# A change to a kernel

A Trainium2 kernel in raw Bass. Each change is traced through the code before it is run; then its result is given, and at the end why.

## The inputs

From the reference program:

~~~python
D_MODEL = 1024
BATCH = 1
SEQ = 256
DEPTH = 2
CHUNK = 64
N_MEM = 256
EPS = 1e-6
MASK_VALUE = -1e30
D_MIX = D_MODEL
HG_HEADS = 4
HG_DIM = D_MIX // 4 // HG_HEADS
D_A = HG_HEADS * HG_DIM
D_B = D_MIX // 4
CONV_W = 3
CONV_GROUPS = 4
D_C = D_MIX - D_A - D_B
MLA_HEADS = 8
MLA_V = D_C // MLA_HEADS
MLA_NOPE = 64
MLA_ROPE = 32
Q_LORA = D_MODEL // 4
KV_LORA = D_MODEL // 8
ROPE_THETA = 10000.0
Q_BLOCK = 128
SPLIT_SIZES = (D_A, D_A, D_A, D_A, D_B, D_B, D_B, Q_LORA, KV_LORA, MLA_ROPE)
D_IN = 4 * D_A + 3 * D_B + Q_LORA + KV_LORA + MLA_ROPE
XA_HEADS = 4
XA_DIM = D_MODEL // XA_HEADS
N_GROUPS = 4
EXPERTS_PER_GROUP = 8
N_EXPERTS = N_GROUPS * EXPERTS_PER_GROUP
TOP_K = 2
D_EXPERT = D_MODEL // 4
kernel_name = 'hybrid_chunk_causal_block'
~~~

The reference program's inputs, by name, type and shape:

~~~text
x: float32 [1, 256, 1024]
mem: float32 [1, 256, 1024]
positions: int32 [1, 256]
norm_mix: float32 [2, 1024]
w_in: float32 [2, 1024, 2208]
hgrn_lower_bounds: float32 [2, 256]
hgrn_norm: float32 [2, 64]
conv_w: float32 [2, 3, 256]
conv_norm: float32 [2, 256]
mla_q_norm: float32 [2, 256]
mla_w_uq: float32 [2, 256, 768]
mla_kv_norm: float32 [2, 128]
mla_w_ukv: float32 [2, 128, 1024]
mla_out_norm: float32 [2, 512]
w_out: float32 [2, 1024, 1024]
norm_cross: float32 [2, 1024]
norm_mem: float32 [2, 1024]
xa_wq: float32 [2, 1024, 1024]
xa_wk: float32 [2, 1024, 1024]
xa_wv: float32 [2, 1024, 1024]
xa_wo: float32 [2, 1024, 1024]
norm_ffn: float32 [2, 1024]
router_group_w: float32 [2, 1024, 4]
router_group_b: float32 [2, 4]
router_expert_w: float32 [2, 4, 1024, 8]
router_expert_b: float32 [2, 4, 8]
expert_w_gate: float32 [2, 32, 1024, 256]
expert_w_up: float32 [2, 32, 1024, 256]
expert_w_down: float32 [2, 32, 256, 1024]
final_norm: float32 [1024]
~~~

## The kernel

This version passes the check below. Parts that the changes do not touch are left out, as marked.

~~~python
from contextlib import ExitStack
import numpy as np
import concourse.bass as bass
from concourse import mybir
# ... lines 5 to 10 stand in the diff
P = 128
L = 2
S = 256
D = 1024
T = S // P
KC = D // P
CHUNK = 64
EPS = 1e-6
DIN = 2208
HD = 64
MH, NOPE, ROPE, MV = 8, 64, 32, 64
QK = NOPE + ROPE
QROWS = NOPE + 2 * ROPE
KV_COLS = 128 + 2 * ROPE
# ... lines 25 to 30 stand in the diff
RING = 6
UNIT = 4096
LEVELS = 5
# ... lines 34 to 53 left out
    chunks = {"uq": 2, "ukv": 1}.get(name, KC)
    return chunks * (n1 - n0)
UNIT_AT = [0]
# ... lines 57 to 59 left out
UNITS_PER_QUAD = 6
STEP_UNITS = QUADS_PER_STEP * UNITS_PER_QUAD
DRAIN = 6
# ... lines 63 to 66 left out
MOE_STEPS = NE // QUAD // QUADS_PER_STEP
# ... lines 68 to 83 left out
    for at, unit in enumerate(units_in_use_order(lay)):
# ... lines 85 to 104 left out
    return next(n for n, use in enumerate(EARLY_USES) if use[:2] == (lay, k))
# ... lines 106 to 117 left out
RING_ORDER, LATER_ROUNDS_AT = [(0, name) for name in FIRST_KEYS_VALUES + OTHERS], []
for _lay in range(L):
    RING_ORDER += expert_ring_units(_lay, range(DRAIN))
    LATER_ROUNDS_AT.append(len(RING_ORDER))
    RING_ORDER += expert_ring_units(_lay, range(DRAIN, QUADS))
    if _lay == 0:
        RING_ORDER += [(1, name) for name in NEXT_BEHIND_LAYER + OTHERS]
# ... lines 125 to 131 stand in the diff
TABLE_W = _at
PARAMS = {}
_at = 0
for _name, _w in [("gains", 4 * KC), ("g_hgrn", 1), ("g_conv", 2), ("g_lat", 3), ("g_out", 4), ("w_conv", 6), ("lb_raw", 2)]:
    PARAMS[_name] = (_at, _w)
# ... lines 137 to 142 stand in the diff
    def put(name, value):
        a, w = TABLES[name]
        t[:, a:a + w] = value
# ... lines 146 to 154 stand in the diff
    freq = np.float32(10000.0) ** (-np.arange(half, dtype=np.float32) * np.float32(2.0) / np.float32(ROPE))
    put("invfreq", freq[i % half][:, None])
# ... lines 157 to 169 left out
LAYER_JOBS = [("mix_xt0", "V", 0), ("mix_xt1", "V", 1), ("mix_xt2", "V", 2), ("mix_xt3", "V", 0),
# ... lines 171 to 179 left out
              ("out0", "V", 7), ("out1", "V", 0), ("out2", "V", 1), ("cross_xt0", "V", 5), ("cross_xt1", "V", 6), ("out3", "V", 2),
              ("xq0", "A", 3), ("xq1", "A", 4), ("cross_xt2", "V", 7), ("cross_xt3", "V", 0), ("xs0", "A", 5), ("xs1", "A", 6),
# ... lines 182 to 188 stand in the diff
JOBS = [(0, *job) for job in KEY_VALUE_JOBS + LAYER_JOBS[4:]]
JOBS += [(0, *job) for job in PLACES]
JOBS += [(1, name, "A", 3) for name in NEXT_IN_QUAD.values()]
JOBS += [(1, *job) for job in MIX_INPUTS[:3] + [("xv2", "A", 3)] + MIX_INPUTS[3:] + LAYER_JOBS[4:] + PLACES]
INDEX = {(lay, name): n for n, (lay, name, _, _) in enumerate(JOBS)}
def emptied(lay, name):
    n = INDEX[lay, name]
    return sum(who == JOBS[n][2] for _, _, who, _ in JOBS[:n + 1])
def last_in_bank(n):
    return max((m for m in range(n) if JOBS[m][3] == JOBS[n][3]), default=None)
def hybrid_trunk(nc, tables, level_masks, a, out):
    with ExitStack() as ctx:
        def sb(name, shape, dt=F32, stack=ctx):
            return stack.enter_context(nc.sbuf_tensor(name, shape, dt))
        def sem(name):
            return ctx.enter_context(nc.semaphore(name))
# ... lines 205 to 218 left out
        w_rout = sb("w_rout", [P, KC, NG + NE])
        b_rout = sb("b_rout", [P, NG + NE])
        ropeT = sb("ropeT", [P, 2, S])
        def pm(lay, name):
            x, w = PARAMS[name]
            return ptab[:, lay, x:x + w]
# ... lines 225 to 231 stand in the diff
        nt = sb("nt", [P, 2])
        minus_half = sb("minus_half", [P, 2])
# ... lines 234 to 236 left out
        def tb(name):
            x, w = TABLES[name]
            return tab[:, x:x + w]
# ... lines 240 to 273 left out
        with ExitStack() as st:
# ... lines 275 to 277 left out
            fT = pT.rearrange("p t h s -> p (t h s)").rearrange("p (c s) -> p c s", c=KC)
            xsm = sb("xsm", [P, 64], F32, st)
        with ExitStack() as st:
            sb("early_rest_experts", [P, EARLY_REST], F32, st)
            hn = sb("hn", [P, T, KC, P], F32, st)
            xT = sb("xT", [P, KC, P], F32, st)
            yy = sb("yy", [P, D], F32, st)
            sel = sb("sel", [P, T, QUAD, SLOTS], F32, st)
            comb = sb("comb", [P, T, QUAD, SLOTS], F32, st)
# ... lines 287 to 293 stand in the diff
            later_place = sb("later_place", [P, T, NE], F32, st)
        behind_mixer = TABLES["blk64"][0]
        last_gain = [ropeT.rearrange("p a s -> p (a s)"), tab[:, behind_mixer:behind_mixer + D // 2]]
# ... lines 297 to 308 stand in the diff
        pe_job, act_emptied, dve_emptied = sem("pe_job"), sem("act_emptied"), sem("dve_emptied")
# ... lines 310 to 316 stand in the diff
        unit_in = [sem(f"unit_in{n}") for n in range(RING)]
        early_in = [sem(f"early_in{n}") for n in range(EARLY)]
# ... lines 319 to 327 left out
        params_in = sem("params_in")
        masks_in = sem("masks_in")
# ... lines 330 to 336 stand in the diff
        rows_turned = sem("rows_turned")
        x_ready = sem("x_ready")
# ... lines 339 to 457 left out
        def _(pe):
# ... lines 459 to 462 left out
            def wait_emptied(of, name):
                who = JOBS[INDEX[of, name]][2]
                pe.wait_ge(act_emptied if who == "A" else dve_emptied, emptied(of, name))
            def begin(name, of=None):
                of = lay if of is None else of
                n = INDEX[of, name]
                m = last_in_bank(n)
                if m is not None:
                    wait_emptied(JOBS[m][0], JOBS[m][1])
                return bank[JOBS[n][3]]
            def opened(name):
                return bank[JOBS[INDEX[lay, name]][3]]
            def after(name):
                wait_emptied(lay, name)
# ... lines 477 to 554 left out
            def free_unit(name, of=None):
                pe.wait_ge(pe_job, INDEX[lay if of is None else of, name] + 1)
                pe.sem_inc(unit_free, 1)
# ... lines 558 to 563 left out
            def freed(buffer):
                return unit_free if buffer is None else early_free
            def gather(E, q):
                pe.wait_ge(E["sel_written"], q + 1)
                for half in range(2):
                    for c in range(4):
                        for t in range(T):
# ... lines 571 to 585 stand in the diff
                        for e in range(QUAD):
                            mm = pe.matmul(bank[2][32 * e:32 * e + 32, :], xT[:, 2 * n + c, 32 * e:32 * e + 32],
                                           w[:, e, :, c], start=(n == 0 and c == 0), stop=(n == 3 and c == 1), tile_position=(0, 32 * e))
                        if n == 0 and c == 0 and free_before is not None:
                            pe.wait_ge(E["m_down"], q * 2)
                            pe.sem_inc(free_before, 1)
                    if n == 3:
                        mm.then_inc(E["m_up"], 1)
                    else:
                        mm.then_inc(freed(buffer), 1)
# ... lines 596 to 639 left out
            def keep_busy(into, n):
                for _ in range(n):
                    pe.matmul(bank[into][:, 0:P], ident, tb("before"), start=True, stop=True)
# ... lines 643 to 674 left out
            for lay in range(L):
# ... lines 676 to 921 left out
                def raw_transposes(t, n):
                    wait_emptied(lay, f"xout{2 * t + n}")
                    o = begin(f"ffn_xt{2 * t + n}")
                    for c in range(4):
                        mm = pe.transpose(o[:, c * P:c * P + P], h[:, t, (4 * n + c) * P:(4 * n + c + 1) * P], ident)
                    mm.then_inc(pe_job, 1)
                def router(o, t, n):
                    after(f"ffn_xt{2 * t + n}")
# ... lines 930 to 935 stand in the diff
                to_rows("xout", oT, base, 1, 1, range(3))
                pe.wait_ge(M["params"], in_layer(lay, "params", 32))
                o = begin("router0")
                router(o, 0, 0)
                router(o, 0, 1).then_inc(pe_job, 1)
                raw_transposes(1, 0)
# ... lines 942 to 958 stand in the diff
                pe.matmul(o[:, 0:NE], tb("before"), chosen[:, 1], start=False, stop=True).then_inc(pe_job, 1)
# ... lines 960 to 967 stand in the diff
                def later_rounds(S, r):
                    with pe.If(r > 1):
                        with pe.Fori(MOE_STEPS, r * MOE_STEPS) as step:
                            base_j = pe.snap(ring_base)
                            pe.reg_add(ring_base, ring_base, LOADED * STEP_UNITS // RING)
                            for g in range(QUADS_PER_STEP):
                                q = step * QUADS_PER_STEP + (g - QUADS)
                                at = LATER_ROUNDS_AT[lay] + g * UNITS_PER_QUAD
# ... lines 976 to 978 left out
                                down(S, q, base_j, [(at + n, None, 0) for n in range(4, 6)])
                                pe.wait_ge(S["m_down"], q * 2 + 2)
                                pe.sem_inc(unit_free, 1)
# ... lines 982 to 988 stand in the diff
                        pe.matmul(o[:, 0:NE], tb("ones"), chosen[:, 1], start=False, stop=True).then_inc(pe_job, 1)
                    if q == 1:
# ... lines 991 to 1044 left out
                pe.sem_inc(freed(units_of(q, 5, 6)[0][1]), 1)
        @block.scalar
        def _(act):
# ... lines 1048 to 1051 left out
            def settle():
                act.wait_ge(M["act_step"], steps[0])
            def job(name, of=None):
# ... lines 1055 to 1060 stand in the diff
                        act.wait_ge(dve_emptied, emptied(lay, f"{ready}{2 * t + n}"))
                    half = slice(n * D // 2, (n + 1) * D // 2)
                    act.activation(junk[:, half], src[:, t, half], ACT.Square, scale=D ** -0.5,
                                   accum_out=ss[:, 2 * t + n:2 * t + n + 1]).then_inc(M["sumsq"], 1)
            def sum_squares_by_halves(junk, of=None):
                for n in range(2):
                    half = slice(n * D // 2, (n + 1) * D // 2)
                    for t in range(T):
                        if of is not None:
                            act.wait_ge(EXPERTS[of]["m_scatter"], 4 * (QUADS - 1) + (2 * n + t + 1))
                        act.activation(junk[:, t, half], h[:, t, half] if of is None else sums(t, n)[:, :], ACT.Square, scale=D ** -0.5,
                                       accum_out=ss[:, 2 * t + n:2 * t + n + 1]).then_inc(M["sumsq"], 1)
            def first_rstd(k, t):
                act.wait_ge(M["meansq"], in_layer(lay, "meansq", k + t + 1))
                act.activation(nt[:, t:t + 1], ms[:, t:t + 1], ACT.Ln).then_inc(M["act_step"], tick())
                settle()
# ... lines 1077 to 1083 stand in the diff
            def copy_out(name, dst, src=None, of=None):
                o = job(name, of)
                act.activation(dst, o[:, :] if src is None else src(o), ACT.Copy).then_inc(act_emptied, 1)
            def keep_memory(of, name):
# ... lines 1088 to 1092 left out
                else:
                    o = job(name, 0)
                    for t in range(T):
                        act.activation(vv[:, t, S * n:S * n + S], o[:, t * S:(t + 1) * S], ACT.Copy,
                                       scale=mem_rs[:, t:t + 1]).then_inc(M["act_step"], tick())
# ... lines 1098 to 1107 left out
            act.dma_start(ptab[:, :, :], a["params"][:, :, :]).then_inc(params_in, 16)
            load_tables(LN_EXP_TABLES)
            act.wait_ge(lb_x, 1)
            act.activation(lb_tmp[:, 0:L], lb_tmp[:, 0:L], ACT.Exp).then_inc(lb_x, 1)
            mrow = kT.rearrange("p c s -> p (c s)").rearrange("p (t d) -> p t d", t=T)
            act.wait_ge(mem_in, 16)
            act.dma_start(mkT[:, 1].bitcast(I32), a["positions"].broadcast_to([P, S])).then_inc(positions_in, 16)
            act.dma_start(hg2.rearrange("p a s -> p (a s)")[:, 0:LEVELS * P], level_masks[:, :]).then_inc(masks_in, 16)
# ... lines 1116 to 1123 stand in the diff
            for lay in range(L):
                E = EXPERTS[lay]
                row = slice(lay, lay + 1)
                act.dma_start(w_rout.rearrange("p c n -> p (c n)"), a["router_w"][row].rearrange("l p n -> p (l n)")).then_inc(M["params"], 16)
                act.dma_start(b_rout[:, :], a["router_b"][row].broadcast_to([P, NG + NE])).then_inc(M["params"], 16)
# ... lines 1129 to 1225 left out
                def exponentials(t):
                    for n in range(2 * t, 2 * t + 2):
                        act.wait_ge(M["x_max"], in_layer(lay, "x_max", n + 1))
                        o = job(f"xs{n}")
                        for k in range(2):
                            x = 2 * n + k
                            i = act.activation(pr[:, n // 2, 2 * (n % 2) + k], o[:, k * S:(k + 1) * S], ACT.Exp, bias=xsm[:, x:x + 1],
                                               scale=XD ** -0.5, accum_out=xsm[:, 8 + x:9 + x])
# ... lines 1234 to 1245 left out
                def start_sums(t, n):
                    act.wait_ge(dve_emptied, emptied(lay, f"xout{2 * t + n}"))
# ... lines 1248 to 1266 stand in the diff
                    act.activation(hid[:, :], bank[2][:, 0:FE], ACT.Silu).then_inc(E["silu"], 1)
                def keep_turns(E, q, odd):
                    act.wait_ge(E["m_turn"], q + 1)
                    act.activation(turned[:, 2 * odd:2 * odd + 4].rearrange("p c s -> p (c s)"), bank[2][:, :], ACT.Copy).then_inc(E["turned"], 1)
                def first_outputs(E, q):
                    act.wait_ge(E["m_down"], q * 2 + 1)
                    act.activation(yy[:, 0:512], bank[0][:, :], ACT.Copy).then_inc(E["ya_ready"], 1)
                def second_outputs(E, q):
                    act.wait_ge(E["m_down"], q * 2 + 2)
                    act.activation(yy[:, 512:1024], bank[1][:, :], ACT.Copy).then_inc(E["yv_ready"], 1)
# ... lines 1277 to 1309 left out
        def _(dve):
# ... lines 1311 to 1314 left out
            def settle():
                dve.wait_ge(M["dve_step"], steps[0])
            def st(i):
                i.then_inc(M["dve_step"], tick())
            def job(name):
                n = INDEX[lay, name]
                dve.wait_ge(pe_job, n + 1)
                return bank[JOBS[n][3]]
            def gone(i):
                i.then_inc(dve_emptied, 1)
# ... lines 1325 to 1327 left out
                dve.tensor_scalar(ms[:, t:t + 1], ss[:, 2 * t:2 * t + 1], ss[:, 2 * t + 1:2 * t + 2], EPS, ALU.add, ALU.add).then_inc(M["meansq"], 1)
# ... lines 1329 to 1342 left out
            def keep_transposes(prefix, gain, t, halves=(0, 1)):
                for n in halves:
                    o = job(f"{prefix}_xt{2 * t + n}")
                    gone(dve.tensor_tensor((fT if prefix == "ffn" else uT)[:, 4 * n:4 * n + 4, t * P:t * P + P], o[:, :].rearrange("p (c s) -> p c s", c=4),
                                           gains[:, gain, 4 * n:4 * n + 4].unsqueeze(2).broadcast_to([P, 4, P]), ALU.mult))
            def add_bank(prefix, t, n):
                hx = h[:, t, 512 * n:512 * n + 512]
                gone(dve.tensor_tensor(hx, hx, job(f"{prefix}{2 * t + n}")[:, :], ALU.add))
# ... lines 1351 to 1381 left out
            dve.tensor_tensor(lb_tab[:, 0, 0], lb_tmp[:, 0], lb_tmp[:, 0], ALU.subtract).then_inc(setup_done, 1)
            dve.tensor_tensor(lb_tmp[:, 2], lb_tmp[:, 0], lb_tmp[:, 1], ALU.add).then_inc(setup_done, 1)
            dve.wait_ge(setup_done, 9)
            dve.tensor_tensor(lb_tab[:, 0, 1], lb_tmp[:, 2], lb_tmp[:, 0], ALU.subtract).then_inc(setup_done, 1)
            dve.memset(states[:, :, :, :], 0.0).then_inc(setup_done, 1)
            dve.wait_ge(setup_done, 11)
            dve.tensor_scalar(lb_tab[:, 1], lb_tab[:, 0], -1.0, 1.0, ALU.mult, ALU.add).then_inc(setup_done, 1)
# ... lines 1389 to 1395 stand in the diff
            dve.wait_ge(setup_done, 14)
            dve.tensor_scalar(nt[:, :], nt[:, :], -0.5, 1.5, ALU.mult, ALU.add).then_inc(setup_done, 1)
            dve.wait_ge(setup_done, 15)
            dve.tensor_tensor(mem_rs[:, :], rs0[:, :], nt[:, :], ALU.mult).then_inc(setup_done, 1)
            dve.wait_ge(setup_done, 16)
            dve.wait_ge(tables_in, 16)
            def rstd_diagonals(n, column, done):
                for t in range(T):
                    dve.tensor_scalar(mV[:, 0, n * S + t * P:n * S + (t + 1) * P], tb("ident"), column[:, t:t + 1], None, ALU.mult).then_inc(done, 1)
# ... lines 1405 to 1415 left out
            for lay in range(L):
                E = EXPERTS[lay]
                gains = pm(lay, "gains").rearrange("p (g c) -> p g c", g=4)
# ... lines 1419 to 1607 left out
                        gone(dve.tensor_scalar(dst[:, :, keys - 64:keys], o[:, :, keys - 64:keys], QK ** -0.5, tb("chunkmask"), ALU.mult, ALU.add))
# ... lines 1609 to 1654 left out
                dve.sem_inc(M["ffn_rstd"], 1)
                add_bank("xout", 1, 0)
                keep_transposes("ffn", 3, 0)
                dve.wait_ge(M["params"], in_layer(lay, "params", 32))
                def seg(x, *shape):
# ... lines 1660 to 1731 stand in the diff
                    dve.tensor_tensor(comb[:, :], sel[:, :], combine[:, :, e].unsqueeze(3).broadcast_to([P, T, QUAD, SLOTS]),
                                      ALU.mult).then_inc(E["comb_written"], 1)
                def experts(q):
                    return slice(q * QUAD, (q + 1) * QUAD)
                def keep_inputs(E, q):
                    for half in range(2):
# ... lines 1738 to 1743 stand in the diff
                def second_outputs(E, q):
# ... lines 1745 to 1756 stand in the diff
                st(dve.tensor_scalar(both, gap, 1.0, None, ALU.add))
                settle()
                st(dve.tensor_tensor(product, sum_g, both, ALU.mult))
# ... lines 1760 to 1772 left out
                def later_rounds(S):
                    r = dve.value_load(rounds_i[0:1, 0:1], min_val=1, max_val=8)
                    with dve.If(r > 1):
                        dve.tensor_copy(later_place[:, :, :], place[:, :, :]).then_inc(S["places_moved"], 1)
                        with dve.Fori(MOE_STEPS, r * MOE_STEPS) as step:
                            dve.reg_mod(half_at, step, MOE_STEPS)
                            first = dve.snap(half_at, min_val=0, max_val=MOE_STEPS - 1) * ne
                            of_step = bass.ds(first, ne)
                            dve.wait_ge(S["places_moved"], step - (MOE_STEPS - 1))
                            dve.tensor_scalar(later_place[:, :, of_step], later_place[:, :, of_step], float(SLOTS), None, ALU.subtract).then_inc(S["places_moved"], 1)
# ... lines 1783 to 1797 left out
                    st(dve.tensor_tensor(over, rounds_f[:, 0:1].broadcast_to([P, 8]), tb("thresholds"), ALU.is_gt))
# ... lines 1799 to 1805 left out
                for q in range(QUADS):
# ... lines 1807 to 1818 left out
                    if q + 1 == DRAIN:
# ... lines 1820 to 1823 left out
                        dve.wait_ge(E["comb_written"], DRAIN + 1)
                        slot_matrix(E, DRAIN + 1, place, experts(DRAIN + 1))
            dve.wait_ge(last_gain_in, 32)
            for t in range(T):
# ... lines 1828 to 1834 stand in the diff
            dve.wait_ge(M["rstd0"], in_layer(L, "rstd0", 1))
            for t in range(T):
                col = slice(t, t + 1)
# ... lines 1838 to 1841 left out
            dve.sem_inc(last_rstd, 1)
            for t in range(T):
                dve.scalar_tensor_tensor(result[:, t, D // 2:D], sums(t, 1)[:, :], rs[:, t:t + 1], last_gain[1], ALU.mult, ALU.mult).then_inc(second_scaled, 1)
        @block.gpsimd
        def _(pool):
# ... lines 1847 to 1852 left out
            done = [0]
# ... lines 1854 to 1871 left out
    for part in (6.28125, 0.0019340515136718750, 2 * np.pi - 6.28125 - 0.0019340515136718750):
# ... lines 1873 to 1888 left out
    return np.concatenate(parts, axis=2)
# ... lines 1890 to 1894 left out
    half = ROPE // 2
# ... lines 1896 to 1953 left out
~~~

## The check

Each version is built for the chip and then run in the instruction-level simulator with its race detector on. The run must end, and the outputs must be finite and agree with the reference within bounds. A version can fail by a data race, a semaphore race, a deadlock, NaN or inf, wrong values, a read of memory that it has not written, or a refusal by the build. The simulator fills memory that was never written with NaN and refuses most reads of bytes that still belong to an earlier tile.

## Change 1, to the kernel above

~~~diff
--- before.py
+++ after.py
@@ -5,6 +5,7 @@
 F32 = mybir.dt.float32
 I32 = mybir.dt.int32
 U8 = mybir.dt.uint8
+U32 = mybir.dt.uint32
 ALU = mybir.AluOpType
 ACT = mybir.ActivationFunctionType
 AX = mybir.AxisListType
@@ -25,6 +26,7 @@
 XH, XD = 4, 256
 NG, EG = 4, 8
 NE = NG * EG
+TOP = 2
 FE = 256
 SLOTS = 32
 QUAD = 4
@@ -125,7 +127,7 @@
 RING_AT = {unit: n for n, unit in enumerate(RING_ORDER)}
 TABLES = {}
 _at = 0
-for _name, _w in [("ident", P), ("ones", P), ("before", P), ("low_numbers", NE), ("thresholds", 8), ("chunkmask", 1), ("invfreq", 1),
+for _name, _w in [("ident", P), ("ones", P), ("before", P), ("numbers", NE), ("slots", SLOTS), ("thresholds", 8), ("chunkmask", 1), ("invfreq", 1),
                   ("sinsign", 1), ("quarter", 1), ("halfpi", 1), ("eps", 1), ("blk64", P), ("pe_sum", P), ("restart", S)]:
     TABLES[_name] = (_at, _w)
     _at += _w
@@ -137,6 +139,8 @@
     _at += _w
 PARAM_W = _at
 LN_EXP_TABLES, SILU_TABLES = 6, 18
+CHOSEN = 2.0 ** 20
+PADS = 4
 def shape_tables():
     t = np.zeros((P, TABLE_W), np.float32)
     i = np.arange(P)
@@ -146,9 +150,10 @@
     put("ident", np.eye(P))
     put("ones", 1.0)
     put("blk64", (i[:, None] // 64 == i[None] // 64))
-    put("before", i[:, None] < i[None])
+    put("before", (i[:, None] < i[None]) - CHOSEN * np.eye(P))
     put("restart", (np.arange(S) % CHUNK != 0)[None])
-    put("low_numbers", np.arange(NE)[None] - NE)
+    put("numbers", np.arange(NE)[None])
+    put("slots", np.arange(SLOTS)[None] - CHOSEN)
     put("thresholds", SLOTS * np.arange(8)[None])
     put("chunkmask", np.where(i < CHUNK, -1e30, 0.0)[:, None])
     half = ROPE // 2
@@ -182,7 +187,7 @@
               ("xq2", "A", 1), ("xq3", "A", 2), ("xt0", "A", 3), ("xt1", "A", 4), ("xs2", "A", 7), ("xs3", "A", 0),
               ("xo0", "V", 5), ("xo1", "V", 6), ("xout0", "V", 1), ("xt2", "A", 2), ("xt3", "A", 3), ("xo2", "V", 4), ("xo3", "V", 5),
               ("xout1", "V", 6), ("xout2", "V", 7), ("ffn_xt0", "V", 0), ("ffn_xt1", "V", 1), ("router0", "V", 3), ("ffn_xt2", "V", 0),
-              ("xout3", "V", 2), ("places0", "V", 1), ("ffn_xt3", "V", 2), ("router1", "V", 3)]
+              ("xout3", "V", 2), ("ffn_xt3", "V", 0), ("places0", "V", 1), ("router1", "V", 3)]
 PLACES = [("places1", "V", 3), ("totals", "V", 3)]
 KEY_VALUE_JOBS = [(name, "V" if name[1] == "k" else "A", n) for n, name in enumerate(FIRST_KEYS_VALUES)]
 MIX_INPUTS = LAYER_JOBS[:4]
@@ -225,7 +230,7 @@
         lb_raw = ptab[:, :, PARAMS["lb_raw"][0]:PARAM_W]
         lb_tab = sb("lb_tab", [P, 2, L, 2])
         lb_tmp = sb("lb_tmp", [P, 4, 2])
-        ss = sb("ss", [P, 4])
+        ss = sb("ss", [P, 5])
         ms = sb("ms", [P, 2])
         rs0 = sb("rs0", [P, 2])
         rs = sb("rs", [P, 2])
@@ -287,7 +292,7 @@
             hid = sb("hid", [P, FE], F32, st)
             turned = states.rearrange("p a b s -> p (a b) s")
             rt = turned.rearrange("p c s -> p (c s)")
-            lg = rt[:, 0:T * (NG + NE)].rearrange("p (t n) -> p t n", t=T)
+            lg = rt[:, 0:T * (PADS + NG + NE)].rearrange("p (t n) -> p t n", t=T)
             combine = sb("combine", [P, T, NE], F32, st)
             chosen = sb("chosen", [P, T, NE], F32, st)
             place = sb("place", [P, T, NE], F32, st)
@@ -297,12 +302,13 @@
         bank = [ctx.enter_context(nc.psum_tensor(f"bank{n}", [P, 512], F32)) for n in range(8)]
         def sums(t, n):
             return bank[4 + 2 * t + n]
-        counts = {"params": 32, "act_step": 0, "dve_step": 0, "sumsq": 12, "meansq": 6, "rstd0": 6, "normed": 6, "sig_q": 1,
+        counts = {"params": 32, "act_step": 0, "dve_step": 0, "sumsq": 13, "meansq": 6, "rstd0": 6, "normed": 6, "sig_q": 1,
                   "sig_g": 1, "fgate": 1, "logf": 1, "diff": 5, "expdiff": 7, "levels_ready": 5, "qk_state": 1, "ktok_scaled": 1,
                   "state_ready": 1, "scores_done": 1, "o_sum": 1, "hg_sq": 1, "hg_rstd": 1, "conv_yb": 1, "conv_sq": 1,
                   "conv_rstd": 1, "lat_sq": 1, "lat_rstd": 1, "lat_ready": 1, "kp_turned": 1, "mixed": 3, "mla_k": 1, "mla_q": 1,
                   "mla_neg": 2, "mla_exp": 16, "mla_p": 2, "mla_osq": 2, "mla_rstd": 2, "x_max": 4, "x_exp": 8, "x_p": 2,
-                  "r_exp": 2, "r_exp_e": 2, "r_chosen": 2, "ffn_rstd": 2, "first_slots": 1}
+                  "r_exp": 2, "r_exp_e": 2, "r_chosen": 2, "ffn_rstd": 2, "first_slots": 1,
+                  "half_done": 2, "half_kept": 3}
         M = {n: sem(n) for n in counts}
         def in_layer(lay, name, n):
             return lay * counts[name] + n
@@ -310,7 +316,7 @@
         of_experts = ["rounds", "sel_written", "comb_written", "m_gather", "m_up", "m_turn", "m_down", "m_scatter",
                       "xt_ready", "silu", "hid_ready", "turned", "ya_ready", "yv_ready"]
         EXPERTS = [{n: sem(f"{n}{lay}") for n in of_experts} for lay in range(L)]
-        LATER_ROUNDS = [{n: sem(f"later_{n}{lay}") for n in of_experts + ["places_moved"]} for lay in range(L)]
+        LATER_ROUNDS = [{n: sem(f"later_{n}{lay}") for n in of_experts[1:] + ["places_moved"]} for lay in range(L)]
         h_moved = sem("h_moved")
         h_back = sem("h_back")
         next_gained = sem("next_gained")
@@ -330,7 +336,6 @@
         positions_in = sem("positions_in")
         mem_sumsq = sem("mem_sumsq")
         mem_meansq = sem("mem_meansq")
-        mem_step = sem("mem_step")
         mem_rstd = sem("mem_rstd")
         mem_gained = sem("mem_gained")
         mem_scaled = sem("mem_scaled")
@@ -571,15 +576,19 @@
                             mm = pe.matmul(bank[half][:, c * P:c * P + P], hn[:, t, half * 4 + c],
                                            sel[:, t].rearrange("p e s -> p (e s)"), start=(t == 0), stop=(t == T - 1))
                     mm.then_inc(E["m_gather"], 1)
+            def gather_chunk(t, half, c):
+                return pe.matmul(bank[half][:, c * P:c * P + P], hn[:, t, half * 4 + c], sel[:, t].rearrange("p e s -> p (e s)"),
+                                 start=(t == 0 and c == 0), stop=(t == T - 1), skip_group_check=(c > 0))
             def gather_tile(t, half):
                 for c in range(4):
-                    mm = pe.matmul(bank[half][:, c * P:c * P + P], hn[:, t, half * 4 + c], sel[:, t].rearrange("p e s -> p (e s)"),
-                                   start=(t == 0 and c == 0), stop=(t == T - 1), skip_group_check=(c > 0))
+                    mm = gather_chunk(t, half, c)
                 return mm
-            def up(E, q, base, units, free_before, part=range(4)):
+            def up(E, q, base, units, free_before, part=range(4), first=False):
                 for n in part:
                     number, buffer, loads = units[n]
-                    if n % 2 == 0:
+                    if first and n == 0:
+                        pe.wait_ge(M["half_kept"], in_layer(lay, "half_kept", 3))
+                    elif n % 2 == 0 or first:
                         pe.wait_ge(E["xt_ready"], q * 2 + (n // 2 + 1))
                     w = unit_memory(base, number, buffer, loads).rearrange("p (w e c f) -> p e w c f", e=QUAD, w=2, c=2)
                     for c in range(2):
@@ -930,6 +939,25 @@
                     for c in range(4 * n, 4 * n + 4):
                         mm = pe.matmul(o[:, 0:NG + NE], fT[:, c, t * P:t * P + P], w_rout[:, c], start=(c == 0), stop=(c == KC - 1))
                     return mm
+                def last_transposes():
+                    o = begin("ffn_xt3")
+                    for half in range(2):
+                        if half == 0:
+                            pe.wait_ge(M["half_kept"], in_layer(lay, "half_kept", 1))
+                        else:
+                            wait_emptied(lay, "xout3")
+                        for c in (2 * half, 2 * half + 1):
+                            mm = pe.transpose(o[:, c * P:c * P + P], h[:, 1, (4 + c) * P:(5 + c) * P], ident)
+                        mm.then_inc(pe_job if half else M["half_done"], 1)
+                def last_of_router(o):
+                    for half in range(2):
+                        if half == 0:
+                            pe.wait_ge(M["half_kept"], in_layer(lay, "half_kept", 2))
+                        else:
+                            after("ffn_xt3")
+                        for c in (4 + 2 * half, 5 + 2 * half):
+                            mm = pe.matmul(o[:, 0:NG + NE], fT[:, c, P:2 * P], w_rout[:, c], start=False, stop=(c == KC - 1))
+                    mm.then_inc(pe_job, 1)
                 raw_transposes(0, 0)
                 raw_transposes(0, 1)
                 free_unit("xout2")
@@ -942,17 +970,17 @@
                 to_rows("xout", oT, base, 1, 1, range(3, KC))
                 r1 = begin("router1")
                 router(r1, 1, 0)
+                free_unit("xout3")
+                last_transposes()
                 pe.wait_ge(M["r_chosen"], in_layer(lay, "r_chosen", 1))
                 pe.matmul(begin("places0")[:, 0:NE], tb("before"), chosen[:, 0], start=True, stop=True).then_inc(pe_job, 1)
-                raw_transposes(1, 1)
-                free_unit("xout3")
-                keep_busy(0, 3)
-                router(r1, 1, 1).then_inc(pe_job, 1)
+                last_of_router(r1)
                 pe.wait_ge(M["normed"], in_layer(lay, "normed", 5))
                 pe.wait_ge(M["first_slots"], in_layer(lay, "first_slots", 1))
                 gather_tile(0, 0)
+                wait_emptied(lay, "places0")
                 gather_tile(0, 1)
-                keep_busy(2, 8)
+                keep_busy(2, 3)
                 pe.wait_ge(M["r_chosen"], in_layer(lay, "r_chosen", 2))
                 o = begin("places1")
                 pe.matmul(o[:, 0:NE], tb("ones"), chosen[:, 0], start=True, stop=False)
@@ -960,8 +988,12 @@
                 keep_busy(2, 3)
                 pe.wait_ge(M["normed"], in_layer(lay, "normed", 6))
                 pe.wait_ge(E["sel_written"], 1)
-                for half in range(2):
-                    gather_tile(1, half).then_inc(E["m_gather"], 1)
+                for c in range(4):
+                    mm = gather_chunk(1, 0, c)
+                    if c == 1:
+                        mm.then_inc(M["half_done"], 1)
+                mm.then_inc(E["m_gather"], 1)
+                gather_tile(1, 1).then_inc(E["m_gather"], 1)
                 def units_of(q, first, behind):
                     ks = [q * UNITS_PER_QUAD + n for n in range(first, behind)]
                     return [(RING_AT.get((lay, k)), early_buffer(lay, k), 0 if early_buffer(lay, k) is None else early_loads(lay, k)) for k in ks]
@@ -982,7 +1014,7 @@
                                 for t in range(T):
                                     scatter(S, q, g % 2, t)
                 for q in range(QUADS - 1):
-                    up(E, q, base, units_of(q, 0, 4), freed(units_of(q - 1, 5, 6)[0][1]) if q and q != DRAIN else None)
+                    up(E, q, base, units_of(q, 0, 4), freed(units_of(q - 1, 5, 6)[0][1]) if q and q != DRAIN else None, first=q == 0)
                     if q == 0:
                         o = begin("totals")
                         pe.matmul(o[:, 0:NE], tb("ones"), chosen[:, 0], start=True, stop=False)
@@ -1055,6 +1087,18 @@
                 n = INDEX[lay if of is None else of, name]
                 act.wait_ge(pe_job, n + 1)
                 return bank[JOBS[n][3]]
+            def last_sum_squares(junk):
+                act.wait_ge(dve_emptied, emptied(lay, "xout2"))
+                act.activation(junk[:, 0:D // 2], h[:, 1, 0:D // 2], ACT.Square, scale=D ** -0.5,
+                               accum_out=ss[:, 2:3]).then_inc(M["sumsq"], 1)
+                for half in range(2):
+                    if half == 0:
+                        act.wait_ge(M["half_kept"], in_layer(lay, "half_kept", 1))
+                    else:
+                        act.wait_ge(dve_emptied, emptied(lay, "xout3"))
+                    x = slice(D // 2 + half * S, D // 2 + (half + 1) * S)
+                    act.activation(junk[:, x], h[:, 1, x], ACT.Square, scale=D ** -0.5,
+                                   accum_out=ss[:, 4 - half:5 - half]).then_inc(M["sumsq"], 1)
             def sum_squares(src, junk, t, ready=None):
                 for n in range(2):
                     if ready:
@@ -1077,7 +1121,7 @@
                 act.activation(rs0[:, t:t + 1], nt[:, t:t + 1], ACT.Exp, scale=-0.5).then_inc(M["rstd0"], 1)
             def last_half_rstd():
                 act.wait_ge(M["meansq"], in_layer(lay, "meansq", 6))
-                act.wait_ge(M["sumsq"], in_layer(lay, "sumsq", 12))
+                act.wait_ge(M["sumsq"], in_layer(lay, "sumsq", 13))
                 act.activation(nt[:, 1:2], ss[:, 3:4], ACT.Ln, bias=ms[:, 1:2]).then_inc(M["act_step"], tick())
                 settle()
                 act.activation(rs0[:, 1:2], nt[:, 1:2], ACT.Exp, scale=-0.5).then_inc(M["rstd0"], 1)
@@ -1116,8 +1160,8 @@
             for t in range(T):
                 act.activation(vv[:, t], mrow[:, t], ACT.Square, accum_out=ss[:, t:t + 1]).then_inc(mem_sumsq, 1)
             act.wait_ge(mem_meansq, 1)
-            act.activation(nt[:, :], ms[:, :], ACT.Ln).then_inc(mem_step, 1)
-            act.wait_ge(mem_step, 1)
+            act.activation(nt[:, :], ms[:, :], ACT.Ln).then_inc(mem_rstd, 1)
+            act.wait_ge(mem_rstd, 1)
             act.activation(rs0[:, :], nt[:, :], ACT.Exp, scale=-0.5).then_inc(mem_rstd, 1)
             act.wait_ge(mem_scaled, 2)
             act.wait_ge(x_in, 16)
@@ -1248,19 +1292,20 @@
                     act.wait_ge(dve_emptied, emptied(lay, ("xo2", "xo3", "xout1", "xout2")[2 * t + n]))
                     act.activation(sums(t, n)[:, :], h[:, t, 512 * n:512 * n + 512], ACT.Copy).then_inc(h_moved, 1)
                 for t in range(T):
-                    sum_squares(h, hn[:, t].rearrange("p c k -> p (c k)"), t, "xout")
                     if t == 0:
+                        sum_squares(h, hn[:, t].rearrange("p c k -> p (c k)"), t, "xout")
                         first_rstd(4, t)
                     else:
+                        last_sum_squares(hn[:, t].rearrange("p c k -> p (c k)"))
                         last_half_rstd()
                     for n in range(2):
                         start_sums(t, n)
                     act.wait_ge(M["ffn_rstd"], in_layer(lay, "ffn_rstd", t + 1))
                     act.activation(hn[:, t].rearrange("p c k -> p (c k)"), h[:, t], ACT.Copy, scale=rs[:, t:t + 1]).then_inc(M["normed"], 1)
                 act.wait_ge(M["r_exp"], in_layer(lay, "r_exp", 1))
-                act.activation(rt[:, 100:108], rt[:, 100:108], ACT.Exp).then_inc(M["r_exp_e"], 1)
+                act.activation(rt[:, 152:160], rt[:, 152:160], ACT.Exp).then_inc(M["r_exp_e"], 1)
                 act.wait_ge(M["r_exp"], in_layer(lay, "r_exp", 2))
-                act.activation(rt[:, 112:114], rt[:, 112:114], ACT.Exp).then_inc(M["r_exp_e"], 1)
+                act.activation(rt[:, 160:162], rt[:, 160:162], ACT.Exp).then_inc(M["r_exp_e"], 1)
                 load_tables(SILU_TABLES)
                 def gates(E, q):
                     act.wait_ge(E["m_up"], q + 1)
@@ -1389,7 +1434,7 @@
             dve.wait_ge(setup_done, 12)
             dve.wait_ge(mem_sumsq, 2)
             dve.tensor_scalar(ms[:, :], ss[:, 0:T], 1.0 / D, EPS, ALU.mult, ALU.add).then_inc(mem_meansq, 1)
-            dve.wait_ge(mem_rstd, 1)
+            dve.wait_ge(mem_rstd, 2)
             dve.tensor_tensor(nt[:, :], rs0[:, :], rs0[:, :], ALU.mult).then_inc(setup_done, 1)
             dve.wait_ge(setup_done, 13)
             dve.tensor_tensor(nt[:, :], nt[:, :], ms[:, :], ALU.mult).then_inc(setup_done, 1)
@@ -1660,72 +1705,79 @@
                     n = int(np.prod(shape))
                     v = rt[:, x:x + n]
                     return v if len(shape) == 1 else v.rearrange("p (a b) -> p a b", a=shape[0])
-                low_numbers = tb("low_numbers")
-                top_g, low, eq_g, penalty, exp_g = seg(80, T), seg(82, T), seg(84, T, NG), seg(92, T, NG), seg(100, T, NG)
-                top1, top2, gap = seg(108, T), seg(110, T), seg(112, T)
-                eq, own, oh1, oh2, rest = (seg(128 + 64 * k, T, NE) for k in range(5))
-                gl, outside = lg[:, :, 0:NG], own
+                largest_g, largest = seg(80, T, 8), seg(112, T, 8)
+                number_g, number = seg(96, T, 8).bitcast(U32), seg(128, T, 8).bitcast(U32)
+                penalty, exp_g, gap = seg(144, T, NG), seg(152, T, NG), seg(160, T)
+                own, oh = seg(192, T, NE), rt[:, 256:256 + T * TOP * NE].rearrange("p (t k e) -> p t k e", t=T, k=TOP)
+                oh1, oh2 = oh[:, :, 0], oh[:, :, 1]
+                padded, of_experts = lg[:, :, 0:PADS + NG], lg[:, :, PADS + NG:PADS + NG + NE]
+                gl, top_g, top1, top2 = lg[:, :, PADS:PADS + NG], largest_g[:, :, 0:1], largest[:, :, 0], largest[:, :, 1]
+                st(dve.memset(lg[:, :, 0:PADS], -3e38))
+                settle()
                 def logits(t):
                     o = job(f"router{t}")
-                    gone(dve.scalar_tensor_tensor(lg[:, t], o[:, 0:NG + NE], rs[:, t:t + 1], b_rout[:, :], ALU.mult, ALU.add))
+                    gone(dve.scalar_tensor_tensor(lg[:, t, PADS:], o[:, 0:NG + NE], rs[:, t:t + 1], b_rout[:, :], ALU.mult, ALU.add))
                     dve.wait_ge(dve_emptied, emptied(lay, f"router{t}"))
-                def first_largest(x, top, t, n, equal):
-                    col = slice(t, t + 1)
-                    st(dve.tensor_reduce(top[:, col], x[:, t], AX.X, ALU.max))
+                def first_largest(top, at, x, t):
+                    st(dve.max(top[:, t], x[:, t]))
                     settle()
-                    st(dve.scalar_tensor_tensor(equal[:, t], x[:, t], top[:, col], low_numbers[:, 0:n], ALU.is_equal, ALU.mult))
-                    settle()
-                    st(dve.tensor_reduce(low[:, col], equal[:, t], AX.X, ALU.min))
+                    st(dve.max_index(at[:, t], top[:, t], x[:, t]))
                     settle()
                 def choose(t):
-                    col = slice(t, t + 1)
-                    first_largest(gl, top_g, t, NG, eq_g)
-                    st(dve.tensor_scalar(penalty[:, t], low_numbers[:, 0:NG], low[:, col], -1e30, ALU.not_equal, ALU.mult))
+                    first_largest(largest_g, number_g, padded, t)
+                    st(dve.tensor_scalar(penalty[:, t], tb("numbers")[:, PADS:PADS + NG], number_g[:, t, 0:1], -1e30, ALU.not_equal, ALU.mult))
                     settle()
-                    st(dve.tensor_tensor(own[:, t].rearrange("p (g e) -> p g e", g=NG), lg[:, t, NG:].rearrange("p (g e) -> p g e", g=NG),
+                    st(dve.tensor_tensor(own[:, t].rearrange("p (g e) -> p g e", g=NG), of_experts[:, t].rearrange("p (g e) -> p g e", g=NG),
                                          penalty[:, t].unsqueeze(2).broadcast_to([P, NG, EG]), ALU.add))
                     settle()
-                    first_largest(own, top1, t, NE, eq)
-                    st(dve.tensor_scalar(oh1[:, t], low_numbers, low[:, col], None, ALU.is_equal))
+                    first_largest(largest, number, own, t)
+                    st(dve.tensor_tensor(oh[:, t], tb("numbers").unsqueeze(1).broadcast_to([P, TOP, NE]),
+                                         number[:, t, 0:TOP].unsqueeze(2).broadcast_to([P, TOP, NE]), ALU.is_equal))
                     settle()
-                    st(dve.scalar_tensor_tensor(rest[:, t], oh1[:, t], -1e30, own[:, t], ALU.mult, ALU.add))
-                    settle()
-                    first_largest(rest, top2, t, NE, eq)
-                    st(dve.tensor_scalar(oh2[:, t], low_numbers, low[:, col], None, ALU.is_equal))
-                    settle()
-                    st(dve.tensor_tensor(chosen[:, t], oh1[:, t], oh2[:, t], ALU.add))
-                    settle()
-                    dve.sem_inc(M["r_chosen"], 1)
-                    st(dve.tensor_scalar(outside[:, t], chosen[:, t], 1e6, -1e6 - SLOTS, ALU.mult, ALU.add))
-                    settle()
-                def put_places(t):
+                    dve.tensor_tensor(chosen[:, t], oh1[:, t], oh2[:, t], ALU.add).then_inc(M["r_chosen"], 1)
+                def first_slots(t, written):
                     o = job(f"places{t}")
-                    gone(dve.tensor_tensor(place[:, t], o[:, 0:NE], outside[:, t], ALU.add))
-                    dve.wait_ge(dve_emptied, emptied(lay, f"places{t}"))
-                def first_slots(t, written):
-                    dve.tensor_tensor(sel[:, t], place[:, t, 0:QUAD].unsqueeze(2).broadcast_to([P, QUAD, SLOTS]),
-                                      tb("low_numbers")[:, NE - SLOTS:NE].unsqueeze(1).broadcast_to([P, QUAD, SLOTS]), ALU.is_equal).then_inc(written, 1)
+                    dve.tensor_tensor(sel[:, t], o[:, 0:QUAD].unsqueeze(2).broadcast_to([P, QUAD, SLOTS]),
+                                      tb("slots").unsqueeze(1).broadcast_to([P, QUAD, SLOTS]), ALU.is_equal).then_inc(written, 1)
+                def keep_places(t):
+                    gone(dve.tensor_copy(place[:, t], job(f"places{t}")[:, 0:NE]))
+                def add_last_bank():
+                    o = job("xout3")
+                    for half in range(2):
+                        x = slice(D // 2 + half * S, D // 2 + (half + 1) * S)
+                        dve.tensor_tensor(h[:, 1, x], h[:, 1, x], o[:, half * S:(half + 1) * S], ALU.add).then_inc(dve_emptied if half else M["half_kept"], 1)
+                def keep_last_transposes():
+                    for half in range(2):
+                        if half == 0:
+                            dve.wait_ge(M["half_done"], in_layer(lay, "half_done", 1))
+                        else:
+                            job("ffn_xt3")
+                        c = slice(4 + 2 * half, 6 + 2 * half)
+                        dve.tensor_tensor(fT[:, c, P:2 * P], bank[JOBS[INDEX[lay, "ffn_xt3"]][3]][:, half * S:(half + 1) * S].rearrange("p (c s) -> p c s", c=2),
+                                          gains[:, 3, c].unsqueeze(2).broadcast_to([P, 2, P]), ALU.mult).then_inc(dve_emptied if half else M["half_kept"], 1)
                 logits(0)
                 keep_transposes("ffn", 3, 1, (0,))
                 choose(0)
                 dve.wait_ge(M["sumsq"], in_layer(lay, "sumsq", 11))
-                dve.tensor_scalar(ms[:, 1:2], ss[:, 2:3], EPS, None, ALU.add).then_inc(M["meansq"], 1)
-                add_bank("xout", 1, 1)
-                put_places(0)
-                first_slots(0, M["first_slots"])
-                keep_transposes("ffn", 3, 1, (1,))
+                st(dve.tensor_scalar(minus_half[:, 1:2], ss[:, 2:3], EPS, None, ALU.add))
+                add_last_bank()
+                settle()
+                dve.wait_ge(M["sumsq"], in_layer(lay, "sumsq", 12))
+                dve.tensor_tensor(ms[:, 1:2], minus_half[:, 1:2], ss[:, 4:5], ALU.add).then_inc(M["meansq"], 1)
+                keep_last_transposes()
                 dve.wait_ge(M["meansq"], in_layer(lay, "meansq", 6))
-                dve.wait_ge(M["sumsq"], in_layer(lay, "sumsq", 12))
+                dve.wait_ge(M["sumsq"], in_layer(lay, "sumsq", 13))
                 st(dve.tensor_scalar(minus_half[:, 1:2], ss[:, 3:4], ms[:, 1:2], -0.5, ALU.add, ALU.mult))
                 refine(4, 1)
                 dve.sem_inc(M["ffn_rstd"], 1)
+                first_slots(0, M["first_slots"])
+                keep_places(0)
                 logits(1)
                 choose(1)
-                put_places(1)
                 ne = QUADS_PER_STEP * QUAD
                 def slot_matrix(E, q, places, e):
                     dve.tensor_tensor(sel[:, :], places[:, :, e].unsqueeze(3).broadcast_to([P, T, QUAD, SLOTS]),
-                                      tb("low_numbers")[:, NE - SLOTS:NE].unsqueeze(1).unsqueeze(1).broadcast_to([P, T, QUAD, SLOTS]),
+                                      tb("slots").unsqueeze(1).unsqueeze(1).broadcast_to([P, T, QUAD, SLOTS]),
                                       ALU.is_equal).then_inc(E["sel_written"], 1)
                 def weighted_slots(E, q, e):
                     dve.wait_ge(E["sel_written"], q + 1)
@@ -1738,6 +1790,16 @@
                         dve.wait_ge(E["m_gather"], q * 2 + (half + 1))
                         dve.tensor_tensor(xT[:, 4 * half:4 * half + 4], bank[half][:, :].rearrange("p (c s) -> p c s", c=4),
                                           gains[:, 3, 4 * half:4 * half + 4].unsqueeze(2).broadcast_to([P, 4, P]), ALU.mult).then_inc(E["xt_ready"], 1)
+                def keep_first_inputs():
+                    for n, (done, count, c0, kept) in enumerate(((M["half_done"], in_layer(lay, "half_done", 2), 0, M["half_kept"]),
+                                                                 (E["m_gather"], 1, 2, E["xt_ready"]))):
+                        dve.wait_ge(done, count)
+                        c = slice(c0, c0 + 2)
+                        dve.tensor_tensor(xT[:, c], bank[0][:, n * S:(n + 1) * S].rearrange("p (c s) -> p c s", c=2),
+                                          gains[:, 3, c].unsqueeze(2).broadcast_to([P, 2, P]), ALU.mult).then_inc(kept, 1)
+                    dve.wait_ge(E["m_gather"], 2)
+                    dve.tensor_tensor(xT[:, 4:8], bank[1][:, :].rearrange("p (c s) -> p c s", c=4),
+                                      gains[:, 3, 4:8].unsqueeze(2).broadcast_to([P, 4, P]), ALU.mult).then_inc(E["xt_ready"], 1)
                 def hidden(E, q):
                     dve.wait_ge(E["silu"], q + 1)
                     dve.tensor_tensor(hid[:, :], hid[:, :], bank[2][:, FE:2 * FE], ALU.mult).then_inc(E["hid_ready"], 1)
@@ -1745,12 +1807,13 @@
                     dve.wait_ge(E["m_down"], q * 2 + 2)
                     dve.tensor_copy(yy[:, 512:1024], bank[1][:, :]).then_inc(E["yv_ready"], 1)
                 first_slots(1, E["sel_written"])
-                st(dve.tensor_tensor(exp_g, gl, top_g.unsqueeze(2).broadcast_to([P, T, NG]), ALU.subtract))
+                st(dve.tensor_tensor(exp_g, gl, top_g.broadcast_to([P, T, NG]), ALU.subtract))
                 st(dve.tensor_tensor(gap, top2, top1, ALU.subtract))
                 settle()
                 dve.sem_inc(M["r_exp"], 2)
-                keep_inputs(E, 0)
-                sum_g, both, product, w1, w2 = seg(114, T), seg(116, T), seg(118, T), seg(120, T), seg(122, T)
+                keep_first_inputs()
+                keep_places(1)
+                sum_g, both, product, w1, w2 = seg(164, T), seg(166, T), seg(168, T), seg(170, T), seg(172, T)
                 dve.wait_ge(M["r_exp_e"], in_layer(lay, "r_exp_e", 1))
                 st(dve.tensor_reduce(sum_g, exp_g, AX.X, ALU.add))
                 dve.wait_ge(M["r_exp_e"], in_layer(lay, "r_exp_e", 2))
@@ -1828,7 +1891,7 @@
                 dve.wait_ge(M["sumsq"], in_layer(L, "sumsq", t + 1))
                 st(dve.tensor_tensor(result[:, t, 0:D // 2], sums(t, 0)[:, :], last_gain[0], ALU.mult))
             dve.wait_ge(M["sumsq"], in_layer(L, "sumsq", 2 * T))
-            dve.scalar_tensor_tensor(ms[:, :], ss[:, 0::2], EPS, ss[:, 1::2], ALU.add, ALU.add).then_inc(M["meansq"], 1)
+            dve.scalar_tensor_tensor(ms[:, :], ss[:, 0:4:2], EPS, ss[:, 1:4:2], ALU.add, ALU.add).then_inc(M["meansq"], 1)
             dve.wait_ge(M["meansq"], in_layer(L, "meansq", 1))
             st(dve.tensor_scalar(minus_half[:, :], ms[:, :], -0.5, None, ALU.mult))
             settle()
~~~

### Trace

1. The diff, in order.
 - `U32` and `TOP` are new. `numbers` and `slots` replace `low_numbers`, and `before` gains a diagonal of -2^20.
 - `ffn_xt3` moves to bank 0, ahead of `places0` (bank 1). `ss` grows to 5 columns, and `lg` gets 4 pads per tile.
 - `sumsq` becomes 13 per layer. `half_done` counts 2 and `half_kept` counts 3. `rounds` leaves `LATER_ROUNDS`, and `mem_step` merges into `mem_rstd`.
 - PE: `gather_chunk`, `up(first=...)`, `last_transposes`, `last_of_router`, and reordered places, gathers and busy matmuls.
 - ACT: `last_sum_squares`, moved exponent columns, a wait for `sumsq` 13.
 - DVE: `max`/`max_index` routing, later `keep_places`, half-bank adds, half-bank transposes and first inputs, and `ss[:, 0:4:2]`.

2. Do the tables still encode slots? For a chosen token the matmul gives count - 2^20, and slot s holds s - 2^20. Both are exact in fp32. An unchosen token gives 0..255, which never matches. Subtracting 32 per later round preserves this. `behind_mixer` still starts 128+128+256 = 512 columns, so the final gain fits. SBUF grows by 32 table floats and one `ss` float, 132 bytes.

3. Does the router scratch overlap? `lg` occupies 0..79, `largest_g` 80..95, `number_g` 96..111, `largest` 112..127, `number` 128..143, penalties 144..151, exponents 152..161, sums 164..173, `own` 192..255 and `oh` 256..383. The old code reached 447. ACT's new 152:160 and 160:162 match. The pads are set before `logits`, followed by `settle()`. `max` receives 8 values for groups and 32 for experts. The winning group index is 4..7, matched by `numbers[:, 4:8]`. The first two expert indices form the two one-hot rows. A uint32 pointer scalar is converted on load, as the Trainium skill's page on DVE scalar operands states. No wrong index follows.

4. Are the job counters in the same order on both sides? PE finishes router0, ffn_xt2, xout3, ffn_xt3, places0, router1. DVE empties those in the same order. The bank 0 predecessor of `ffn_xt3` is `ffn_xt2`, emptied before `choose(0)`. Bank 3 keeps router1 until `logits(1)`, then goes to places1. `gather_tile(0, 1)` waits for places0 before overwriting bank 1. These waits close reuse.

5. `sumsq` by hand: ten increments precede the last ffn tile. The three new activations make 11 (`ss[2]`), 12 (`ss[4]`) and 13 (`ss[3]`). DVE reads `ss[2]` after 11 into `minus_half`, adds `ss[4]` after 12, and reads `ss[3]` after 13. ACT also waits for 13. Layer 1 ends at 26, the base used by the final normalization. `ss[:, 0:4:2]` and `ss[:, 1:4:2]` both have two columns, excluding the temporary.

6. Could the half semaphores deadlock? In layer 0 DVE makes `half_kept` 1 after adding columns 512..767. PE transposes these and makes `half_done` 1. DVE keeps them and makes `half_kept` 2. PE later makes `half_done` 2 at gather chunk 1; DVE copies chunks 0,1 and makes `half_kept` 3. `up` uses 3, then `xt_ready` 1, then 2. In layer 1 the targets are 4,5,6 and 3,4. Each has a single producing engine, and no wait cycle appears.

7. Is `place` safe without the old wait in `put_places`? `keep_places(0)` is followed by the `logits(1)` wait for router1, whose `dve_emptied` target is greater, and by many settles. `keep_places(1)` precedes the `sum_g` and `both` settles before later slot matrices. The totals matmul additionally waits for places1 to be emptied. No missing readiness is established. The first gather uses `sel`, and its wait is on `first_slots` and `sel_written`.

8. Memory reciprocal: ACT's logarithm raises `mem_rstd` to 1, its exponential to 2, and DVE now waits for 2. The printed wait is moved correctly. Other uses of `rounds` in later rounds are omitted, so they do not support a fault.

9. Do halves of one PSUM bank remain separated? In `last_transposes`, c=0,1 write bank 0 columns 0..255 and increment `half_done`. PE then waits only for `xout3`, already incremented by `add_last_bank`, and writes columns 256..511 of bank 0. DVE meanwhile passes `half_done` and reads `bank[...][:, half * S:(half + 1) * S]`, columns 0..255. PE does not wait for `half_kept` 2 before its second pair. Their bytes are disjoint, but both cover partitions 0..127 of the same bank. ACT's sumsq 12 delays DVE; it does not order the read after PE's second pair.

10. The same question applies more tightly to the first gather. At c=1, `mm.then_inc(M["half_done"], 1)` releases DVE. `keep_first_inputs` immediately reads bank 0 columns 0..255. PE continues without a wait with c=2,3 into columns 256..511 of bank 0. The wait for `m_gather` 1 guards DVE's second read, not its first. The Trainium skill's PSUM page states that a PE write and VectorE read of the same bank and quadrant collide even at disjoint columns, and requires guarding by bank and quadrant. Column separation therefore does not close the hazard.

11. Is the accumulation itself damaged? Tile 0 starts bank 0 only at c=0; later columns write with cleared bits. Tile 1 uses start false throughout and adds to all four chunks. No intervening PE write touches bank 0. The completed chunks would otherwise have correct arithmetic.

12. The forecast is a PSUM conflict under the race check. Routing and counters otherwise trace cleanly. The uncertain point is whether the detector judges PSUM by bank, as the chip does, or only by overlapping bytes. Of the two exposed places, the transpose overlap is possible first and the gather overlap is more direct, because PE continues immediately after releasing DVE.

Verdict before the run: it fails with a data race (chance of passing: 43 in 100).

### Result

The version failed with a data race.

~~~text
PsumBankConflict: PSUM bank conflict (core 0): DVE READ(bank0) and the earlier PE WRITE(bank0) both use PSUM bank 0, partitions 0-31, and nothing orders them: the earlier instruction is PE instruction #732 and engine DVE is only synchronized with PE instructions through #730.
Prior Instruction I-1584 :  PE Matmult out=[dt.float32@bank0_set+384:[[512, 128], [1, 128]]] in=[dt.float32@tab_set:[[974, 128], [1, 128]], dt.float32@early4_set+1920:[[4096, 128], [1, 128]]] start_tensor_calc=True stop_tensor_calc=True is_transpose=True tile_size=(128, 128) tile_position=(0, 0)  update:S[pe_job]++1
Current Instruction I-5604 : DVE TensorTensor wait:S[half_done]>=1 out=[dt.float32@pT_set+1152:[[2048, 128], [256, 2], [1, 128]]] in=[dt.float32@bank0_set:[[512, 128], [1, 256]], dt.float32@ptab_set+28:[[100, 128], [1, 2], [0, 128]]] op=AluOpType.mult  update:S[half_kept]++1
~~~

## Trying a fix

Step 9 found this fault: PE's second pair of transposes (#732, `bank0_set+384`, raising `pe_job`) is unordered with DVE's `half_done` >= 1 read of bank 0, synchronized only through #730. Step 10's gather has the same slip. Each PE write needs another bank or a wait for the read.

~~~diff
--- before.py
+++ after.py
@@ -947,4 +947,5 @@
                         else:
                             wait_emptied(lay, "xout3")
+                            o = opened("xout3")
                         for c in (2 * half, 2 * half + 1):
                             mm = pe.transpose(o[:, c * P:c * P + P], h[:, 1, (4 + c) * P:(5 + c) * P], ident)
@@ -989,10 +990,12 @@
                 pe.wait_ge(M["normed"], in_layer(lay, "normed", 6))
                 pe.wait_ge(E["sel_written"], 1)
-                for c in range(4):
+                for c in range(2):
                     mm = gather_chunk(1, 0, c)
-                    if c == 1:
-                        mm.then_inc(M["half_done"], 1)
+                mm.then_inc(M["half_done"], 1)
+                gather_tile(1, 1).then_inc(E["m_gather"], 1)
+                pe.wait_ge(M["half_kept"], in_layer(lay, "half_kept", 3))
+                for c in range(2, 4):
+                    mm = gather_chunk(1, 0, c)
                 mm.then_inc(E["m_gather"], 1)
-                gather_tile(1, 1).then_inc(E["m_gather"], 1)
                 def units_of(q, first, behind):
                     ks = [q * UNITS_PER_QUAD + n for n in range(first, behind)]
@@ -1754,5 +1757,6 @@
                             job("ffn_xt3")
                         c = slice(4 + 2 * half, 6 + 2 * half)
-                        dve.tensor_tensor(fT[:, c, P:2 * P], bank[JOBS[INDEX[lay, "ffn_xt3"]][3]][:, half * S:(half + 1) * S].rearrange("p (c s) -> p c s", c=2),
+                        o = bank[JOBS[INDEX[lay, "xout3" if half else "ffn_xt3"]][3]]
+                        dve.tensor_tensor(fT[:, c, P:2 * P], o[:, half * S:(half + 1) * S].rearrange("p (c s) -> p c s", c=2),
                                           gains[:, 3, c].unsqueeze(2).broadcast_to([P, 2, P]), ALU.mult).then_inc(dve_emptied if half else M["half_kept"], 1)
                 logits(0)
@@ -1793,5 +1797,5 @@
                 def keep_first_inputs():
                     for n, (done, count, c0, kept) in enumerate(((M["half_done"], in_layer(lay, "half_done", 2), 0, M["half_kept"]),
-                                                                 (E["m_gather"], 1, 2, E["xt_ready"]))):
+                                                                 (E["m_gather"], 2, 2, E["xt_ready"]))):
                         dve.wait_ge(done, count)
                         c = slice(c0, c0 + 2)
~~~

The second transposes go to bank 2 once `xout3` is emptied; `last_of_router` waits for `ffn_xt3` before `keep_busy` writes that bank. The gather fills bank 1 while DVE reads bank 0, then waits for `half_kept` 3. That count needs only `half_done` 2, so no cycle forms, and semaphore totals and `xT` order stay the same. The remaining risk is another fault hidden behind this one, such as a same-engine read in left-out lines. Chance of passing: 77 in 100.

The patched version passed the check.

The run confirms that both exposed reads together are now ordered or separated for the checker; the gather hunk was not tested alone, and the patched version was not run on a chip. By the code this cures the fault. Early half reads remain. DVE's copy of gather chunks 2 and 3 can no longer overlap TensorE's bank 1 gather. No further place shows.

## Why change 1 failed

The deciding rule is that of the Trainium skill's PSUM page: guard PSUM by bank and quadrant, since disjoint columns still collide. Before the change, `raw_transposes` signalled once, after all four chunks, and DVE waited for that `pe_job`; the first gather likewise raised `m_gather` only after all four chunks of a bank.

A chip would be exposed too. By that page an actual overlap raises `PSUM_COLLISION` and mostly returns wrong data to a reader. ACT's delay may keep the transpose pair apart in time, which was not run.

The trace in hindsight. Step 9 decided it: it holds on the pair, the missing order and the limits of `sumsq` 12.

Step 7 is thin: its "settles" wait on `dve_step`, while `keep_places(1)` raises `dve_emptied`, so they cover that copy only through VectorE's in-order queue. Step 8 leaves `rounds` to omitted lines.

The result settles step 12's doubt: the checker judges by bank, not by overlapping bytes.

Step 10's conflict is supported by the code, but no message names it. The patched version mends both places at once, so its pass does not show that the gather would have failed alone.

To carry over. When a change signals half of a PSUM bank so that VectorE or ScalarE can read early, check that TensorE writes nothing more in that bank and quadrant until the read is done; separate columns do not help.
